# A change to a kernel

A Trainium2 kernel in raw Bass. Each change is traced through the code before it is run; then its result is given, and at the end why.

## The inputs

From the reference program:

~~~python
D_MODEL = 1024
BATCH = 1
SEQ = 128
DEPTH = 2
DEC_BATCH = 1
DEC_SEQ = 512
PAST_LEN = 128
GRID_W = 64
N_EVEN = (DEPTH + 1) // 2
N_ODD = DEPTH // 2
EPS = 1e-6
Q_BLOCK = 128
ROPE_BASE = 10000.0
B_HEADS = 8
B_KV_HEADS = 2
B_HEAD_DIM = 64
A_HEADS = 4
A_QK_DIM = 64
A_V_DIM = 128
A_CHUNK = 64
EVEN_IN = B_HEADS * B_HEAD_DIM + 2 * B_KV_HEADS * B_HEAD_DIM + A_HEADS * (2 * A_QK_DIM + 2 * A_V_DIM) + 4 * A_HEADS
EVEN_MIX = B_HEADS * B_HEAD_DIM + A_HEADS * A_V_DIM
C_HEADS = 8
C_Q_LORA = 384
C_KV_LORA = 256
C_NOPE = 64
C_ROPE = 32
C_V = 64
D_RNN = 512
RG_BLOCKS = 8
RG_BW = D_RNN // RG_BLOCKS
RG_C = 8.0
CONV_W = 4
CONV_LEFT = 2
ODD_IN = C_Q_LORA + C_KV_LORA + C_ROPE + 2 * D_RNN
ODD_MIX = C_HEADS * C_V + D_RNN
N_EXPERTS = 16
EXPERT_FF = 512
EC_CAPACITY = 2
kernel_name = 'hybrid_diffusion_prefix_step'
~~~

The reference program's inputs, by name, type and shape:

~~~text
x_prompt: float32 [1, 128, 1024]
x_sample: float32 [1, 512, 1024]
state_mlstm_C: float32 [1, 1, 2, 4, 64, 128]
state_mlstm_n: float32 [1, 1, 2, 4, 64]
state_mlstm_m: float32 [1, 1, 2, 4]
cache_gqa_k: float32 [1, 1, 128, 2, 64]
cache_gqa_v: float32 [1, 1, 128, 2, 64]
cache_mla_ckv: float32 [1, 1, 128, 256]
cache_mla_krope: float32 [1, 1, 128, 32]
state_rglru_h: float32 [1, 1, 2, 512]
c: float32 [1, 1024]
c_ctx: float32 [1024]
norm1_w: float32 [2, 1024]
norm2_w: float32 [2, 1024]
final_norm_w: float32 [1024]
ada_w: float32 [2, 1024, 6144]
ada_b: float32 [2, 6144]
ev_w_in: float32 [1, 1024, 2320]
ev_w_out: float32 [1, 1024, 1024]
gqa_q_norm: float32 [1, 64]
gqa_k_norm: float32 [1, 64]
mlstm_gate_b: float32 [1, 16]
mlstm_norm_w: float32 [1, 512]
od_w_in: float32 [1, 1024, 1696]
od_w_out: float32 [1, 1024, 1024]
mla_q_norm: float32 [1, 384]
mla_kv_norm: float32 [1, 256]
mla_w_uq: float32 [1, 384, 768]
mla_w_ukv: float32 [1, 256, 1024]
rg_conv_w: float32 [1, 4, 512]
rg_conv_b: float32 [1, 512]
rg_wa: float32 [1, 2, 8, 64, 64]
rg_ba: float32 [1, 2, 512]
rg_wx: float32 [1, 2, 8, 64, 64]
rg_bx: float32 [1, 2, 512]
rg_lambda: float32 [1, 2, 512]
router_w: float32 [2, 1024, 16]
exp_w_gate: float32 [2, 16, 1024, 512]
exp_w_up: float32 [2, 16, 1024, 512]
exp_w_down: float32 [2, 16, 512, 1024]
~~~

## The kernel

This version passes the check below. Parts that the changes do not touch are left out, as marked.

~~~python
import itertools
import math
from contextlib import ExitStack
import concourse.bass as bass
from concourse import mybir
F32 = mybir.dt.float32
F32R = mybir.dt.float32r
U32 = mybir.dt.uint32
I32 = mybir.dt.int32
BF16 = mybir.dt.bfloat16
ALU = mybir.AluOpType
ACT = mybir.ActivationFunctionType
AX = mybir.AxisListType
P = 128
# ... lines 15 to 17 left out
NT = NS + NP
TILES = NT // P
ST = NS // P
PT = ST
EPS = 1e-6
BH, BKV, BD = 8, 2, 64
AH, AQ, AV = 4, 64, 128
EVEN_IN = BH * BD + 2 * BKV * BD + AH * (2 * AQ + 2 * AV) + 4 * AH
C_QB, C_KB, C_VB = 0, BH * BD, (BH + BKV) * BD
C_QA = C_VB + BKV * BD
C_KA = C_QA + AH * AQ
C_VA = C_KA + AH * AQ
C_OA = C_VA + AH * (AV + 1)
C_GA = C_OA + AH * AV
PROJ_W = C_GA + 4 * AH
# ... lines 33 to 41 left out
class Steps:
    def __init__(self, eng, sem):
        self.eng, self.sem, self.n = eng, sem, 0
    def __call__(self, ins):
        self.n += 1
        ins.then_inc(self.sem, 1)
# ... lines 48 to 50 left out
    def link(self, ins):
        self(ins)
        self.wait()
# ... lines 54 to 68 left out
def build(nc, A, O):
    ctx = ExitStack()
    with ctx:
# ... lines 72 to 92 left out
        xT = sb("xT", [P, KD, NT])
        xr = sb("xr", [P, TILES, D])
        proj = sb("proj", [P, TILES, PROJ_W])
        ident = sb("ident", [P, P])
        small = sb("small", [P, 640])
        hold = sb("hold", [P, 2, D])
        psum = ctx.enter_context(nc.psum_tensor("psum", [P, 8, 512], F32))
        def bank(n, w=512):
            return psum[:, n, 0:w]
# ... lines 102 to 138 left out
        def start(after_rows):
            s = {n: sem("m_" + n) for n in ("consts", "bias", "cT", "silu", "done", "own", "rows", "stored")}
            s_in = [sem(f"m_in{k}") for k in range(KD)]
            bufs = [projf[:, 2048 * i:2048 * (i + 1)] for i in range(5)] + mod_buf
            with nc.Block("start") as block:
                @block.sync
                def _(sp):
                    sp.dma_start(c_rows[0:KD, :], A["c"].rearrange("a (k p) -> (a k) p", p=P)).then_inc(s["consts"], 16)
                    sp.dma_start(c_rows[KD:2 * KD, :], A["c_ctx"].rearrange("(k p) -> k p", p=P)).then_inc(s["consts"], 16)
                    sp.dma_start(ident[:, :], A["ident"]).then_inc(s["consts"], 16)
# ... lines 149 to 158 left out
                def _(pe):
                    pe.wait_ge(s["consts"], 16 * 3)
                    pe.transpose(bank(0)[:, 0:2 * KD], c_rows[0:2 * KD, :], ident[0:2 * KD, 0:2 * KD]).then_inc(s["cT"], 1)
# ... lines 162 to 171 left out
                def _(dve):
                    own = Steps(dve, s["own"])
                    dve.wait_ge(s["bias"], 16 * GRP)
# ... lines 175 to 178 left out
        NCUT = len(FRONT_CUTS)
# ... lines 180 to 224 left out
        def col(kind, d, t, h=0, n=1):
            at = 32 * d + AH * t + h
            return cols[:, kind, at:at + n]
        def values_of(t, lo=0, n=AH):
            return proj[:, t, C_VA + 129 * lo:C_VA + 129 * (lo + n)].rearrange("p (h e) -> p h e", e=AV + 1)
        def front(x_in, w_in):
            s = {n: sem("f0_" + n) for n in ("mods", "mods_ctx", "gb", "ssq", "root", "own", "mown", "scaled", "xm", "turned", "copied", "mm", "act", "dve",
# ... lines 232 to 237 left out
            shift, scale, nw = spots[0:4:2], spots[1:4:2], spots[4]
            junk = psum[:, 6:8, :].rearrange("p a n -> p (a n)")
            ssq, rstd = small[:, 0:TILES], small[:, 8:8 + TILES]
# ... lines 241 to 243 left out
            weights = [front_weight(i) for i in range(NCUT)]
# ... lines 245 to 283 left out
            with nc.Block("front") as block:
                @block.sync
                def _(sp):
                    def mods(cond, done):
                        for j in range(2):
                            sp.dma_start((shift, scale)[j][cond], mod_rows[0, cond:cond + 1, j * D:(j + 1) * D].to_broadcast([P, D])).then_inc(done, 16)
                    def weight(i):
                        sp.wait_ge(s["mm"], TILES * (i - 1))
                        sp.dma_start(weights[i][0], weights[i][3]).then_inc(w_in[i], 16)
                    def rope_tables():
                        sp.wait_ge(s["turned"], 2 * TILES)
# ... lines 295 to 298 left out
                    def late_loads():
                        sp.wait_ge(s["mm"], 4 * TILES)
                        st, sn = A["state_mlstm_C"][0, 0], A["state_mlstm_n"][0, 0]
                        for r in range(2):
                            for d in range(2):
                                sp.dma_start(carry[r * 64:r * 64 + 64, d, :, 0:AV], st[d, r::2].rearrange("j d e -> d j e")).then_inc(s["late"], 16)
                                with nc.allow_non_contiguous_dma(reason="256 words"):
                                    sp.dma_start(carry[r * 64:r * 64 + 64, d, :, AV:AV + 1], sn[d, r::2].rearrange("j (d e) -> d j e", e=1)).then_inc(s["late"], 16)
# ... lines 307 to 339 left out
                    sp.dma_start(O[5][0, 0].rearrange("s h d -> s (h d)"), proj[:, PT, C_KB:C_KB + P]).then_inc(s["out"], 16)
                    sp.dma_start(O[6][0, 0].rearrange("s h d -> s (h d)"), proj[:, PT, C_VB:C_VB + P]).then_inc(s["out"], 16)
# ... lines 342 to 346 left out
                def _(pe):
# ... lines 348 to 363 left out
                    def turn(n):
                        pe.wait_ge(s["xm"], n + 1)
                        for h in range(2):
# ... lines 367 to 370 left out
                            mm.then_inc(s["turned"], 1)
# ... lines 372 to 399 left out
                    def group(g):
# ... lines 401 to 417 left out
                        else:
                            pe.wait_ge(s["act"], act_done(3 * TILES + t))
                            pe.wait_ge(s["dve"], dve_done(3 * TILES + t))
                            for j in range(2):
                                mm = pe.transpose(bank(b)[:, j * P:(j + 1) * P], proj[:, t, C_KA + j * P:C_KA + (j + 1) * P], ident[:, :])
# ... lines 423 to 435 left out
                def _(act):
                    own = Steps(act, s["aown"])
                    def root(t):
                        act.wait_ge(x_in[t], 16)
                        act.activation(junk, xr[:, t, :], ACT.Square, accum_out=ssq[:, t:t + 1]).then_inc(s["ssq"], 1)
                        act.wait_ge(s["ssq"], t + 1)
                        act.activation(rstd[:, t:t + 1], ssq[:, t:t + 1], ACT.Sqrt, scale=1.0 / D, bias=EPS).then_inc(s["root"], 1)
                    def weights_high(i):
                        raw, high = weights[i][0:2]
# ... lines 445 to 447 left out
                        for k in range(0, KD, 2):
                            act.activation(high[:, k:k + 2, :], raw[:, k:k + 2, :], ACT.Copy).then_inc(s["whigh"], 1)
                    def evict(n):
# ... lines 451 to 455 left out
                        if i == 0:
                            ins = act.activation(proj[:, t, C_OA + 256:C_OA + 512], src[:, 0:256], ACT.Sigmoid)
                        elif i < 3:
                            ins = act.activation(proj[:, t, 512 * (i - 1):512 * i], src, ACT.Copy)
                        elif i == 3:
                            act.activation(proj[:, t, C_KA:C_KA + 256], src[:, 0:256], ACT.Copy, scale=AQ ** -0.5).then_inc(s["half"], 1)
                            ins = act.activation(values_of(t, 0, 2)[:, :, 0:AV], src[:, 256:512].rearrange("p (h e) -> p h e", e=AV), ACT.Copy)
                        else:
                            act.activation(values_of(t, 2, 2)[:, :, 0:AV], src[:, 0:256].rearrange("p (h e) -> p h e", e=AV), ACT.Copy).then_inc(s["half"], 1)
                            ins = act.activation(proj[:, t, C_OA:C_OA + 256], src[:, 256:512], ACT.Sigmoid)
                        ins.then_inc(s["act"], 1)
                    def gate(step):
                        if step == 1:
                            act.wait_ge(s["gL"], 2)
                            own.link(act.activation(g_b[0:GR], g_f[0:GR], ACT.Abs))
                            own.link(act.activation(g_b[0:GR], g_b[0:GR], ACT.Exp, scale=-1.0))
                            act.activation(g_b[0:GR], g_b[0:GR], ACT.Ln, bias=1.0).then_inc(s["gB"], 1)
                        elif step == 3:
                            act.wait_ge(s["gM"], 2)
                            act.activation(g_w1[0:GR], g_m[0:GR], ACT.Exp, scale=-1.0, bias=mp52[0:GR]).then_inc(s["gE"], 1)
                            act.activation(g_en[0:GR], g_en[0:GR], ACT.Exp, scale=-1.0).then_inc(s["gE"], 1)
                            act.activation(g_wk[0:GR], g_a[0:GR], ACT.Exp, bias=nme[0:GR]).then_inc(s["gE"], 1)
                    def group(g):
# ... lines 479 to 481 left out
                        if what == "q":
                            act.wait_ge(s["group"], g + 1)
                            act.activation(qT[:, :, tok], bank(b).rearrange("p (j c) -> p j c", j=4), ACT.Copy).then_inc(s["g_act"], 1)
                        elif what == "mk":
                            act.wait_ge(s["group"], g + 1)
                            act.activation(mkT[:, :, tok], bank(b, 256).rearrange("p (j c) -> p j c", j=2), ACT.Copy).then_inc(s["g_act"], 1)
                    for t in range(TILES):
                        root(t)
                    weights_high(0)
                    for what, n in plan:
                        if what == "turn":
                            for h in range(2):
                                act.wait_ge(s["turned"], 2 * n + h + 1)
                                act.activation(xTh[:, 4 * h:4 * h + 4, n * P:(n + 1) * P], bank(4 + h).rearrange("p (k c) -> p k c", k=4),
                                               ACT.Copy).then_inc(s["copied"], 1)
# ... lines 497 to 502 left out
                        elif what == "norm_a":
# ... lines 504 to 507 left out
                            act.activation(roped[:, n % 2, :], proj[:, n, 0:640], ACT.Square).then_inc(s["sq"], 1)
                            act.wait_ge(s["hsum"], n + 1)
                            act.activation(hroot[:, 10 * n:10 * n + 10], hsum[:, 10 * n:10 * n + 10], ACT.Sqrt, scale=1.0 / BD, bias=EPS).then_inc(s["hroot"], 1)
# ... lines 511 to 513 left out
                def _(dve):
                    own = Steps(dve, s["own"])
                    mown = Steps(dve, s["mown"])
                    def scale_rows(t):
                        if t in (0, ST):
# ... lines 519 to 521 left out
                            own(dve.scalar_tensor_tensor(out=scale[t // ST], in0=scale[t // ST], scalar=1.0, in1=nw, op0=ALU.add, op1=ALU.mult))
                        dve.wait_ge(s["root"], t + 1)
                        own.link(dve.reciprocal(rstd[:, t:t + 1], rstd[:, t:t + 1]))
                        if t >= 2:
                            dve.wait_ge(s["turned"], 2 * (t - 1))
                        dve.scalar_tensor_tensor(out=xm[:, t % 2, :], in0=xr[:, t, :], scalar=rstd[:, t:t + 1],
                                                 in1=scale[t // ST], op0=ALU.mult, op1=ALU.mult).then_inc(s["scaled"], 1)
                    def weights_low(i):
                        raw, high, low = weights[i][0:3]
# ... lines 531 to 533 left out
                    def evict(n):
# ... lines 535 to 539 left out
                        if i == 0:
# ... lines 541 to 543 left out
                            ins = dve.tensor_tensor(graw[:, :, t, :], src[:, 256:272].rearrange("p (k h) -> p k h", h=AH), gate_b.rearrange("p (k h) -> p k h", h=AH), ALU.add)
                        elif i < 3:
                            ins = dve.tensor_copy(proj[:, t, 512 * (i - 1):512 * i], src)
                        else:
                            dve.tensor_scalar(proj[:, t, C_KA:C_KA + 256], src[:, 0:256], AQ ** -0.5, None, ALU.mult).then_inc(s["half"], 1)
                            ins = dve.tensor_copy(values_of(t, 0, 2)[:, :, 0:AV], src[:, 256:512].rearrange("p (h e) -> p h e", e=AV))
                        ins.then_inc(s["dve"], 1)
                    def gate(step):
# ... lines 552 to 583 left out
                            dve.sem_inc(s["S"], 1)
                        elif step == 3:
                            dve.wait_ge(s["mp"], 1)
                            own.link(dve.tensor_tensor(tmp5[0:GR], onehot_step[0:GR], psum[0:GR, 5, 16:21], ALU.mult))
                            own.link(dve.tensor_reduce(mp52[0:GR], tmp5[0:GR], AX.X, ALU.add))
# ... lines 589 to 607 left out
                    def norm_b(t):
# ... lines 609 to 611 left out
                        own.link(dve.reciprocal(r, r))
                        qk = proj[:, t, 0:640]
# ... lines 614 to 622 left out
                    def norm_c(t):
                        if t < ST:
                            dve.wait_ge(s["rot"], 4 * (t + 1))
                            own(dve.tensor_tensor(paired(t), by_group(roped[:, t % 2, 0:512]), by_group(turned_q[:, t % 2, 0:512]), ALU.add))
                            own.link(dve.tensor_tensor(proj[:, t, 512:640], roped[:, t % 2, 512:640], turned_q[:, t % 2, 512:640], ALU.add))
# ... lines 628 to 645 left out
                    for what, n in plan:
                        if what == "turn":
                            for h in range(2):
                                dve.wait_ge(s["copied"], 2 * n + h + 1)
# ... lines 650 to 659 left out
                        elif what == "norm_a":
                            dve.wait_ge(s["sq"], n + 1)
                            dve.tensor_reduce(hsum[:, 10 * n:10 * n + 10], heads(roped[:, n % 2, :]), AX.X, ALU.add).then_inc(s["hsum"], 1)
# ... lines 663 to 668 left out
                        elif what == "piece" and n % KD == KD - 1:
                            c = pieces[n][0]
                            dve.wait_ge(s["used"], n + 1)
                            dve.wait_ge(s[f"bias{c % 2}"], 16 * GRP * (n // KD // 2 + 1))
# ... lines 673 to 675 left out
                def _(pool):
# ... lines 677 to 686 left out
                    pool.memset(proj[:, :, C_VA + AV:C_VA + AH * (AV + 1):AV + 1], 1.0).then_inc(s["ones"], 1)
                    pool.wait_ge(s["tabs"], 16 * 6)
                    pool.tensor_copy(pick, pick_raw).then_inc(s["pick"], 1)
                    for t in range(ST):
# ... lines 691 to 693 left out
                        x = proj[:, t, 0:640].rearrange("p (h a u i) -> p h a u i", a=2, u=2, i=16)
                        o = turned_q[:, t % 2, :].rearrange("p (h a u i) -> p h a u i", a=2, u=2, i=16)
                        sn = tabs[:, t, 1, :].rearrange("p (a u i) -> p a u i", a=2, u=2)
                        for u in range(2):
                            for a in range(2):
                                pool.tensor_tensor(o[:, :, a, u, :], x[:, :, a, 1 - u, :], sn[:, a, u, :].unsqueeze(1).to_broadcast([P, 10, 16]), ALU.mult).then_inc(s["rot"], 1)
                    pool.wait_ge(s["roped"], TILES)
                    pool.memset(kT[1][0:64, :], 0.0).then_inc(s["zero"], 1)
                    pool.wait_ge(s["mm"], 4 * TILES)
                    pool.memset(kT[0][64:P, :], 0.0).then_inc(s["zero"], 1)
                    pool.wait_ge(s["late"], 16 * 11)
                    pool.wait_ge(s["zero"], 4)
                    pool.tensor_copy(identb[:, :], ident[:, :]).then_inc(s["bits"], 1)
                    pool.tensor_copy(maskb[:, :, :], masks).then_inc(s["bits"], 1)
# ... lines 708 to 714 stand in the diff
            KW = s2(4, AH, AQ)
            QW = s2(2, AH * AQ)
            mq1 = s2(2, 2, NS)
            sq = s2(512)
            w = num_w
            dn = small[:, 0:8]
            ssq, rs = small[:, 32:52], small[:, 64:84]
            HA = proj[:, :, C_VA:C_VA + AH * AV]
            OA = proj[:, :, C_OA:C_OA + AH * AV]
            def turn_of(d, i):
                return i if d == 0 else ST - 1 - i
            steps = [(d, i) for i in range(ST) for d in range(2)]
            sums = steps[:-2] + [(0, ST), (1, ST)]
            def tile_of(d, i):
                return PT if i == ST else turn_of(d, i)
            def state(d, i):
                return carry[:, d] if i == 0 else CS[:, d, i - 1]
            order = [PT, 0, 1, 2, 3]
            CARRIED = len(steps) - 2
            with nc.Block("mlstm") as block:
                @block.gpsimd
                def _(pool):
                    for n, (d, i) in enumerate(steps):
# ... lines 738 to 740 left out
                        pool.tensor_tensor(QW[:, n % 2, :].rearrange("p (h d) -> p h d", d=AQ), proj[:, t, C_QA:C_QA + AH * AQ].rearrange("p (h d) -> p h d", d=AQ),
                                           col(1, d, t, 0, AH).unsqueeze(2).to_broadcast([P, AH, AQ]), ALU.mult).then_inc(s["qw"], 1)
                    for t in range(TILES):
                        pool.tensor_tensor(OA[:, t], OA[:, t], w, ALU.mult).then_inc(s["ow"], 1)
                @block.tensor
                def _(pe):
# ... lines 747 to 757 left out
                    def turn_query(n):
# ... lines 759 to 761 left out
                        for j in range(2):
                            mm = pe.transpose(bank(2 + n % 2)[:, j * P:(j + 1) * P], QW[:, n % 2, j * P:(j + 1) * P], ident[:, :])
                        mm.then_inc(s["qt"], 1)
                    def bounds(i, d):
                        t = order[i]
                        if i:
                            pe.wait_ge(s["E"], 2 * (i - 1) + d + 1)
                        pe.matmul(bank(2 + d).rearrange("p (i n) -> p i n", i=4), identb[:, :], maskb[:, d, :].unsqueeze(1).to_broadcast([P, 4, P]),
                                  start=True, stop=False, skip_group_check=True)
                        for n in range(4):
                            r, j = n // 2, n % 2
                            mm = pe.matmul(psum[:, 2 + d, n * P:(n + 1) * P], pick[0:64 + GR, 32 * d + AH * t + 2 * j + r:32 * d + AH * t + 2 * j + r + 1].to_broadcast([64 + GR, P]), nm_r[0:64 + GR, :],
                                           start=False, stop=(n == 3), skip_group_check=True)
                        mm.then_inc(s["mask"], 1)
                    def scores(i):
                        tok = slice(order[i] * P, (order[i] + 1) * P)
                        if i:
                            pe.wait_ge(s["W"], 2 * i)
                        for j in range(2):
                            for r in range(2):
                                mm = pe.matmul(psum[:, r, j * P:(j + 1) * P], mkT[r * 64:r * 64 + 64, j, tok],
                                               mqT[r * 64:r * 64 + 64, j, tok], start=True, stop=True)
                        mm.then_inc(s["st"], 1)
                    def from_state(i, d):
                        t = order[i]
                        for j in range(2):
                            for r in range(2):
                                pe.matmul(psum[:, 4 + 2 * d + r, j * 129:(j + 1) * 129], mq1[r * 64:r * 64 + 64, d, j, t * P:(t + 1) * P],
                                          state(d, turn_of(d, t))[r * 64:r * 64 + 64, j, :], start=(j == 0), stop=False, skip_group_check=True)
                    def from_tile(i, d):
                        t = order[i]
                        pe.wait_ge(s["W"], 2 * i + d + 1)
                        for j in range(2):
                            for r in range(2):
                                mm = pe.matmul(psum[:, 4 + 2 * d + r, j * 129:(j + 1) * 129], E[:, i % 2, d, 2 * r + j, :],
# ... lines 797 to 825 stand in the diff
                @block.scalar
                def _(act):
                    def exponent(i, d):
                        t = order[i]
                        act.wait_ge(s["mask"], 2 * i + d + 1)
                        if i >= 2:
                            act.wait_ge(s["out"], 2 * (i - 2) + d + 1)
                        for n in range(4):
                            r, j = n // 2, n % 2
# ... lines 835 to 841 stand in the diff
                            cp = act.activation(HA[:, order[i], h * AV:(h + 1) * AV], psum[:, 4 + r, j * 129:j * 129 + AV], ACT.Copy, scale=dn[:, n:n + 1])
                        cp.then_inc(s["fwd"], 1)
                    def squares(i):
                        act.wait_ge(s["both"], i + 1)
                        if i:
                            act.wait_ge(s["ssq"], i)
                        act.activation(sq, HA[:, order[i]], ACT.Square).then_inc(s["sq"], 1)
                    for n, (d, i) in enumerate(steps):
# ... lines 850 to 869 stand in the diff
                    def weigh_keys(u):
                        d, i = sums[u]
                        t = tile_of(d, i)
                        if u >= 4:
                            dve.wait_ge(s["upd"], u - 3)
                        dve.tensor_tensor(KW[:, u % 4], proj[:, t, C_KA:C_KA + AH * AQ].rearrange("p (h d) -> p h d", d=AQ),
                                          col(3, d, t, 0, AH).unsqueeze(2).to_broadcast([P, AH, AQ]), ALU.mult).then_inc(s["kw"], 1)
                    def next_state(u):
                        d, i = sums[u]
                        dve.wait_ge(s["upd"], u + 1)
                        if i == ST:
                            dve.tensor_copy(carryp[:, d].rearrange("p j e -> p (j e)"), bank(4 + u % 4, 258)).then_inc(s["carry"], 1)
                            return
                        if u >= 2:
                            dve.wait_ge(s["carry"], u - 1)
                        for j in range(2):
                            ins = dve.scalar_tensor_tensor(out=state(d, i + 1)[:, j, :], in0=state(d, i)[:, j, :], scalar=dec[:, j, 5 * d + tile_of(d, i):5 * d + tile_of(d, i) + 1],
                                                           in1=bank(4 + u % 4)[:, j * 129:(j + 1) * 129], op0=ALU.mult, op1=ALU.add)
                            if j == 0:
                                own(ins)
                        ins.then_inc(s["carry"], 1)
                    def weights(i, d):
                        dve.wait_ge(s["st"], i + 1)
# ... lines 893 to 912 stand in the diff
                            h = 2 * j + r
                            dst = HA[:, t, h * AV:(h + 1) * AV]
                            ins = dve.scalar_tensor_tensor(out=dst, in0=psum[:, 6 + r, j * 129:j * 129 + AV], scalar=dn[:, 4 + n:5 + n], in1=dst,
# ... lines 916 to 946 stand in the diff
                    for d in range(2):
                        for r in range(2):
                            sp.dma_start(O[2][0, 0, d, r::2].rearrange("j d e -> d j e"), carryp[r * 64:r * 64 + 64, d, :, 0:AV]).then_inc(s["h"], 16)
                            with nc.allow_non_contiguous_dma(reason="words"):
                                sp.dma_start(O[3][0, 0, d, r::2].rearrange("j (d e) -> d j e", e=1), carryp[r * 64:r * 64 + 64, d, :, AV:AV + 1]).then_inc(s["h"], 16)
                    with nc.allow_non_contiguous_dma(reason="words"):
                        sp.dma_start(O[4][0, 0].rearrange("d (h e) -> (d h) e", e=1), mn8[0:8]).then_inc(s["h"], 16)
                    sp.wait_ge(s["h"], 16 * 9)
        def attention(name, heads, scale, q_of, k_of, v_of, slots, tmp, extra=None):
            s = {n: sem(f"{name}_{n}") for n in ("s", "max", "p", "sum", "n", "na", "t", "c0", "c1", "o", "out", "own")}
            extra = extra or {}
            NB = 4
# ... lines 959 to 966 left out
            def scores(u):
                b = 2 * (u % 2)
                return psum[:, b:b + 2, 0:HALF] if wide[u] else psum[:, b, 0:P]
# ... lines 970 to 979 left out
            with nc.Block(name) as block:
# ... lines 981 to 985 left out
                def _(pe):
                    def turn(u):
# ... lines 988 to 992 left out
                        for j in range(TILES if wide[u] else 1):
                            mm = pe.transpose(psum[:, 4 + j // 4, (j % 4) * P:(j % 4 + 1) * P], Pb[:, u % NB, j * P:(j + 1) * P], ident[:, :])
                        mm.then_inc(s["t"], 1)
                    def values(pair):
# ... lines 997 to 1005 left out
                        for r in range(2):
                            h = 2 * pair + r
                            mm = pe.matmul(psum[64 * r:64 * r + 64, 7, 0:P], v_of(h, PT, 0), ctxT[:, h % 4, :], start=True, stop=True)
# ... lines 1009 to 1029 left out
                def _(dve):
                    if "vector" in extra:
                        extra["vector"](dve)
                    own = Steps(dve, s["own"])
                    def take(pair):
                        dve.wait_ge(s["o"], pair + 1)
                        dve.tensor_copy(xT[:, pair, 0:NS], psum[:, 6, :]).then_inc(s["out"], 1)
                        dve.tensor_copy(xT[:, pair, NS:NT], psum[:, 7, 0:P]).then_inc(s["out"], 1)
                    for i in range(N + NB - 1):
                        if i < N:
                            dve.wait_ge(s["s"], i + 1)
                            own.link(dve.tensor_reduce(mx[:, i % NB:i % NB + 1], scores(i), AX.XY if wide[i] else AX.X, ALU.max))
                            if i >= NB:
                                dve.wait_ge(s["p"], i - NB + 1)
                            dve.tensor_scalar(nb[:, i % NB:i % NB + 1], mx[:, i % NB:i % NB + 1], -scale, None, ALU.mult).then_inc(s["max"], 1)
                        if 1 <= i <= N:
# ... lines 1046 to 1049 left out
                            dve.reciprocal(rr[:, u % NB:u % NB + 1], rsum[:, u % NB:u % NB + 1]).then_inc(s["sum"], 1)
# ... lines 1051 to 1066 left out
                def _(act):
                    if "scalar" in extra:
                        extra["scalar"](act)
                    for i in range(N + NB - 1):
                        if i < N:
# ... lines 1072 to 1074 left out
                            act.activation(rows(i), scores(i), ACT.Exp, bias=nb[:, i % NB:i % NB + 1], scale=scale,
                                           accum_out=rsum[:, i % NB:i % NB + 1]).then_inc(s["p"], 1)
                        if 1 <= i <= N and by_act(i - 1):
                            u = i - 1
                            act.wait_ge(s["sum"], u + 1)
                            act.activation(Pb[:, u % NB, :], Pb[:, u % NB, :], ACT.Copy, scale=rr[:, u % NB:u % NB + 1]).then_inc(s["na"], 1)
                        if i >= NB - 1:
# ... lines 1082 to 1084 left out
                            if wide[u]:
                                if t == 0 and h >= NSL:
                                    act.wait_ge(s["o"], (h - NSL) // 2 + 1)
                                act.activation(slots[h % NSL][:, 4, t * P:(t + 1) * P], psum[:, 5, 0:P], ACT.Copy).then_inc(s["c1"], 1)
# ... lines 1089 to 1122 left out
        PLACE_OF = {w: m for m, w in enumerate(EXPERT_ORDER)}
        NSLOT, NHIGH, HW = 8, 6, 2048
        SLOT_AT = (4, 5, 2, 3, 0, 1, 6, 7)
        span_of = {n: place[n] for n in ("ring", "xT", "xr")}
        assert span_of["xT"] == span_of["ring"] + 4 * 6 * 4096 and span_of["xr"] == span_of["xT"] + 4 * KD * NT
        wraw = [nc.alloc_sbuf_tensor_at(f"wraw{i}", [P, 4096], F32, offset=place["ring"] + 4 * 4096 * SLOT_AT[i]) for i in range(NSLOT)]
        wlow = [nc.alloc_sbuf_tensor_at(f"wlow{i}", [P, 4096], F32R, offset=place["ring"] + 4 * 4096 * SLOT_AT[i]) for i in range(NSLOT)]
        def load_weights(sp, l, m, ready):
            n, e = EXPERT_ORDER[m]
            src = A[EXPERT_W[n]][l, e].rearrange("(p k) n -> p (k n)", p=P)
            sp.dma_start(wraw[m % NSLOT][:, :], src).then_inc(ready[m % NSLOT], 16)
        def expert_semaphores(l):
            return [sem(f"x{l}_w{i}") for i in range(NSLOT)]
        def out_and_route(l, early, ready):
            s = {n: sem(f"o{l}_{n}") for n in ("mods", "mm", "gx", "x", "sq", "root", "own", "xm", "turned", "copied",
# ... lines 1138 to 1150 left out
            ssq, rstd, mxs, sums = small[:, 0:5], small[:, 8:13], small[:, 16:21], small[:, 24:29]
            lg = (bank(7)[:, 0:ST * NE], bank(2)[:, 0:NE])
            affb = (psum[0:NE, 6, :], psum[0:NE, 3, 0:P])
            trunk = (slice(0, ST), slice(PT, TILES))
            with nc.Block(f"out_{l}") as block:
                @block.sync
                def _(sp):
# ... lines 1158 to 1163 left out
                    for m in range(2):
                        load_weights(sp, l, m, ready)
                    for t in range(TILES):
# ... lines 1167 to 1170 left out
                        if t == PT:
                            sp.wait_ge(s["mm"], 2 * TILES)
                            for m in range(2, 6):
                                load_weights(sp, l, m, ready)
# ... lines 1175 to 1178 left out
                def _(pe):
# ... lines 1180 to 1194 left out
                    def turn(t):
                        pe.wait_ge(s["xm"], t + 1)
                        for h in range(2):
                            if t >= 1:
                                pe.wait_ge(s["copied"], 2 * (t - 1) + h + 1)
                            for k in range(4):
                                mm = pe.transpose(bank(4 + h)[:, k * P:(k + 1) * P], xm[:, t % 2, (4 * h + k) * P:(4 * h + k + 1) * P], ident[:, :])
                            mm.then_inc(s["turned"], 1)
                    def logits(t):
                        pe.wait_ge(s["copied"], 2 * t + 2)
                        dst = lg[0][:, t * NE:(t + 1) * NE] if t < ST else lg[1]
                        for k in range(KD):
                            mm = pe.matmul(dst, xT[:, k, t * P:(t + 1) * P], rw[:, k, :], start=(k == 0), stop=(k == KD - 1))
                        mm.then_inc(s["lg"], 1)
                    def turn_affinities(c):
                        pe.wait_ge(s["aff"], c + 1)
                        for t in range(trunk[c].start, trunk[c].stop):
                            mm = pe.transpose(affb[c][:, (t % ST) * P:(t % ST + 1) * P], soft[:, t, :], ident[:, :])
# ... lines 1213 to 1222 left out
                    product(PT, 0)
                    turn(ST - 1)
                    logits(ST - 1)
                    product(PT, 1)
                    turn_affinities(0)
                    turn(PT)
                    logits(PT)
                    turn_affinities(1)
                    pe.wait_ge(s["top"], 1)
                    pe.transpose(bank(4)[0:CAP, 0:NE], idxf[0:NE, :], ident[0:NE, 0:NE])
                    pe.transpose(bank(4)[0:CAP, NE:2 * NE], vals[0:NE, :], ident[0:NE, 0:NE]).then_inc(s["it"], 1)
                @block.vector
                def _(dve):
                    own = Steps(dve, s["own"])
# ... lines 1237 to 1243 left out
                    def norm(t):
                        dve.wait_ge(s["root"], t + 1)
                        own.link(dve.reciprocal(rstd[:, t:t + 1], rstd[:, t:t + 1]))
                        if t >= 2:
                            dve.wait_ge(s["turned"], 2 * (t - 1))
# ... lines 1249 to 1302 left out
                    dve.wait_ge(s["root"], PT + 1)
                    own.link(dve.reciprocal(rstd[:, PT:TILES], rstd[:, PT:TILES]))
                    dve.wait_ge(s["turned"], 2 * (PT - 1))
                    dve.wait_ge(s[f"row{PT % 2}"], 16 * (PT // 2))
# ... lines 1307 to 1320 left out
                def _(pool):
# ... lines 1322 to 1325 left out
                    for h in range(2):
# ... lines 1327 to 1329 left out
                        pool.tensor_tensor(xr[:, PT, half], xr[:, PT, half], g2[:, h, :], ALU.add).then_inc(s["x"], 1)
                    pool.wait_ge(s["recip"], 1)
                    pool.tensor_tensor(xm[:, PT % 2, :], xm[:, PT % 2, :], mods[:, 1, 0, :], ALU.add).then_inc(s["xm"], 1)
                @block.scalar
                def _(act):
                    def root(t):
                        act.wait_ge(s["x"], 2 * (t + 1))
                        act.activation(junk, xr[:, t, :], ACT.Square, accum_out=ssq[:, t:t + 1]).then_inc(s["sq"], 1)
                        act.wait_ge(s["sq"], t + 1)
                        act.activation(rstd[:, t:t + 1], ssq[:, t:t + 1], ACT.Sqrt, scale=1.0 / D, bias=EPS).then_inc(s["root"], 1)
                    def turn_copy(t):
                        for h in range(2):
                            act.wait_ge(s["turned"], 2 * t + h + 1)
                            if h == 0:
                                act.wait_ge(s["mm"], 2 * t + 2)
                            act.activation(xT[:, 4 * h:4 * h + 4, t * P:(t + 1) * P], bank(4 + h).rearrange("p (k c) -> p k c", k=4), ACT.Copy).then_inc(s["copied"], 1)
                    def exponent(c):
                        act.wait_ge(s["mx"], c + 1)
                        act.activation(soft[:, trunk[c]], soft[:, trunk[c]], ACT.Exp).then_inc(s["ex"], 1)
                    def rows_high(t):
                        if t >= 2:
                            act.wait_ge(s["mm"], 2 * (t - 1))
                        act.activation(xh[:, t % 2], xT[:, :, t * P:(t + 1) * P], ACT.Copy).then_inc(s["xhigh"], 1)
                    rows_high(0)
                    act.wait_ge(early["w"], 16)
                    for q in range(4):
                        act.activation(wv_high[:, 2 * q:2 * q + 2, :], wv[:, 2 * q:2 * q + 2, :], ACT.Copy).then_inc(s["whigh"], 1)
# ... lines 1357 to 1364 left out
                    for h in range(2):
                        act.wait_ge(s["mm"], 2 * PT + h + 1)
                        act.activation(g2[:, h, :], bank((2 * PT + h) % 4), ACT.Copy).then_inc(s["pt"], 1)
# ... lines 1368 to 1380 left out
        def experts(l, ready, following, x_in):
            s = {n: sem(f"x{l}_{n}") for n in ("g2", "gat0", "gat1", "xT", "xH", "xL", "hs", "hid", "hT", "hH", "hL",
# ... lines 1383 to 1401 left out
            with nc.Block(f"experts_{l}") as block:
# ... lines 1403 to 1422 left out
                def _(pool):
                    def gather(e):
                        if e >= 2:
                            pool.wait_ge(s["xT"], 2 * (e - 1))
# ... lines 1427 to 1445 left out
                def _(pe):
                    def turn(e):
# ... lines 1448 to 1450 left out
                        for h in range(2):
                            for k in range(4):
                                mm = pe.transpose(bank(h)[:, k * CAP:(k + 1) * CAP], xg[0:CAP, e % 2, 4 * h + k::KD], ident[0:CAP, 0:CAP])
                            mm.then_inc(s["xT"], 1)
# ... lines 1455 to 1509 left out
                def _(act):
                    def weights_high(m):
                        act.wait_ge(ready[m % NSLOT], 16 * (m // NSLOT + 1))
                        for h in range(2):
                            if m >= 3:
                                act.wait_ge(s["mm"] if h else s["half"], m - 2)
                            act.activation(high_of(m, h), raw_of(m, h), ACT.Copy).then_inc(s["high"], 1)
                    def turn_high(e):
                        if e:
                            act.wait_ge(s["mm"], PLACE_OF[1, e - 1] + 1)
                        for h in range(2):
                            act.wait_ge(s["xT"], 2 * e + h + 1)
                            act.activation(xgT[:, 0, 4 * h:4 * h + 4, :], bank(h)[:, 0:4 * CAP].rearrange("p (k c) -> p k c", k=4), ACT.Copy).then_inc(s["xH"], 1)
# ... lines 1523 to 1527 left out
                    def hidden_high(e):
# ... lines 1529 to 1531 left out
                        act.activation(hidT[:, 0], bank(6)[:, 0:FB * CAP].rearrange("p (k c) -> p k c", k=FB), ACT.Copy).then_inc(s["hH"], 1)
                    def weigh(e):
# ... lines 1534 to 1536 left out
                        for c in range(2):
                            act.activation(ye[0:CAP, c * 512:(c + 1) * 512], bank(4 + c)[0:CAP, :], ACT.Copy, scale=gate[:, e:e + 1]).then_inc(s["ys"], 1)
# ... lines 1539 to 1558 left out
                    for c in range(2):
                        part = slice(c * 512, (c + 1) * 512)
                        act.wait_ge(s["last"], c + 1)
                        act.activation(y_high[0:CAP, part], y_last[0:CAP, part], ACT.Copy).then_inc(s["lasthigh"], 1)
                @block.vector
                def _(dve):
# ... lines 1565 to 1603 left out
                    for c in range(2):
                        part = slice(c * 512, (c + 1) * 512)
                        dve.scalar_tensor_tensor(out=y_last[0:CAP, part], in0=bank(4 + c)[0:CAP, :], scalar=gate[:, NE - 1:NE], in1=g2[0:CAP, part],
                                                 op0=ALU.mult, op1=ALU.mult).then_inc(s["last"], 1)
# ... lines 1608 to 1653 left out
        def odd_ahead():
# ... lines 1655 to 1677 left out
            def vector_before(dve):
                own = Steps(dve, s["own"])
# ... lines 1680 to 1682 left out
                for c in range(2):
                    scale = par[:, 2 * KD * c + KD:2 * KD * (c + 1)]
# ... lines 1685 to 1691 left out
        def odd_front(x_in):
# ... lines 1693 to 1696 left out
            ssq, rstd = small[:, 0:TILES], small[:, 8:8 + TILES]
# ... lines 1698 to 1739 left out
            with nc.Block("odd_front") as block:
# ... lines 1741 to 1896 left out
                def _(act):
                    own = Steps(act, s["aown"])
                    def root(t):
# ... lines 1900 to 1926 left out
                    def sigmoids(f):
                        if f == 1:
                            act.wait_ge(s["sc"], 16)
                        for d in range(2):
                            for kind in range(2):
# ... lines 1932 to 1935 left out
                                bias = parcol(("rg_ba", "rg_bx")[kind], 4 * d + f)
# ... lines 1937 to 1958 left out
                    for what, n in plan:
# ... lines 1960 to 1966 left out
                        elif what == "apply":
# ... lines 1968 to 1971 left out
                            for k in range(4, KD):
                                ins = act.activation(xm[:, n % 2, k * P:(k + 1) * P], bank(5 + 2 * (n % 2))[:, (k - 4) * P:(k - 3) * P], ACT.Identity,
                                                     scale=par[:, c + KD + k:c + KD + k + 1], bias=par[:, c + k:c + k + 1])
# ... lines 1975 to 2027 left out
                def _(dve):
                    own = Steps(dve, s["own"])
                    def apply(t):
# ... lines 2031 to 2034 left out
                        for k in range(4):
                            ins = dve.tensor_scalar(xm[:, t % 2, k * P:(k + 1) * P], bank(4 + 2 * (t % 2))[:, k * P:(k + 1) * P],
# ... lines 2037 to 2114 left out
                            dve.tensor_tensor(xr[:, n, :], xr[:, n, :], psum[:, SEL_BANK[n]:SEL_BANK[n] + 2, :].rearrange("p a n -> p (a n)"), ALU.add).then_inc(s["add"], 1)
# ... lines 2116 to 2167 left out
        def final_norm(x_in):
# ... lines 2169 to 2171 left out
            ssq, rstd = small[:, 0:TILES], small[:, 8:8 + TILES]
# ... lines 2173 to 2200 left out
                        dve.tensor_tensor(xr[:, t, :], xr[:, t, :], psum[:, SEL_BANK[t]:SEL_BANK[t] + 2, :].rearrange("p a n -> p (a n)"), ALU.add).then_inc(s["add"], 1)
# ... lines 2202 to 2235 left out
        ready = expert_semaphores(0)
# ... lines 2237 to 2247 left out
        ready = expert_semaphores(1)
# ... lines 2249 to 2297 left out
~~~

## The check

Each version is built for the chip and then run in the instruction-level simulator with its race detector on. The run must end, and the outputs must be finite and agree with the reference within bounds. A version can fail by a data race, a semaphore race, a deadlock, NaN or inf, wrong values, a read of memory that it has not written, or a refusal by the build. The simulator fills memory that was never written with NaN and refuses most reads of bytes that still belong to an earlier tile. The race detector takes semaphore waits and drains, with what follows from them, as order. Queue order serves between TensorE's matmuls and transposes, except in the row-tile case below; on another engine it does not order a compute instruction's write after an earlier compute instruction's read, whatever the distance. It also counts as data races, when nothing orders them, two engines on one PSUM bank and 32-partition quadrant, reads included; two matmuls from different row tiles of one tiling mode into one bank and quadrant; and two Pool instructions in which different Q7 cores both read or both write the same 16 partitions, the cores being counted from each operand's start partition. A wait on an engine's compute instruction covers its earlier compute instructions. Most reads of SBUF or PSUM bytes last written under another tensor's name are refused, padding included.

## Change 1, to the kernel above

~~~diff
--- before.py
+++ after.py
@@ -708,7 +708,7 @@
         def mlstm():
             s = {n: sem("ml_" + n) for n in ("kw", "upd", "carry", "qw", "qt", "qc", "ow",
                                              "mask", "E", "st", "W", "inter", "out", "own", "dn", "fwd", "both", "sq", "ssq", "root",
-                                             "ready", "turned", "copied", "h")}
+                                             "last_root", "ready", "turned", "copied", "h")}
             s2 = Carve(ringf)
             E = s2(2, 2, 4, P)
             CS = s2(2, ST - 1, 2, AV + 1)
@@ -797,29 +797,35 @@
                                                values_of(t)[:, 2 * j + r, :], start=(t == PT and j == 0), stop=(j == 1), skip_group_check=True)
                         mm.then_inc(s["out"], 1)
                     def turn(n):
+                        t = order[n]
                         pe.wait_ge(s["ready"], n + 1)
                         if n >= 4:
                             pe.wait_ge(s["copied"], n - 3)
                         for k in range(4):
-                            mm = pe.transpose(bank(n % 4)[:, k * P:(k + 1) * P], HA[:, n, k * P:(k + 1) * P], ident[:, :])
+                            mm = pe.transpose(bank(n % 4)[:, k * P:(k + 1) * P], HA[:, t, k * P:(k + 1) * P], ident[:, :])
                         mm.then_inc(s["turned"], 1)
                     for u in range(len(sums)):
                         add_sum(u)
                         turn_query(u)
                     pe.wait_ge(s["qc"], len(steps))
+                    bounds(0, 0)
+                    bounds(0, 1)
+                    scores(0)
                     for i, t in enumerate(order):
-                        bounds(i, 0)
-                        bounds(i, 1)
-                        scores(i)
+                        if i + 1 < TILES:
+                            bounds(i + 1, 0)
                         if i == 0:
                             pe.wait_ge(s["carry"], len(sums))
                         else:
                             pe.wait_ge(s["fwd"], i)
+                            from_state(i, 0)
+                        from_tile(i, 0)
+                        if i + 1 < TILES:
+                            bounds(i + 1, 1)
+                            scores(i + 1)
+                        if i:
                             pe.wait_ge(s["both"], i)
-                        for d in range(2):
-                            if t != PT:
-                                from_state(i, d)
-                        from_tile(i, 0)
+                            from_state(i, 1)
                         from_tile(i, 1)
                     for n in range(TILES):
                         turn(n)
@@ -835,7 +841,7 @@
                             ex = act.activation(E[:, i % 2, d, n, :], psum[:, 2 + d, n * P:(n + 1) * P], ACT.Exp, bias=col(0, d, t, 2 * j + r))
                         ex.then_inc(s["E"], 1)
                     def forward(i):
-                        act.wait_ge(s["dn"], i + 1)
+                        act.wait_ge(s["dn"], 2 * i + 1)
                         for n in range(4):
                             r, j = n // 2, n % 2
                             h = 2 * j + r
@@ -850,20 +856,23 @@
                         t = turn_of(d, i)
                         act.wait_ge(s["qt"], n + 1)
                         act.activation(mq1[:, d, :, t * P:(t + 1) * P], bank(2 + n % 2, 256).rearrange("p (j c) -> p j c", j=2), ACT.Copy).then_inc(s["qc"], 1)
+                    exponent(0, 0)
+                    exponent(0, 1)
                     for i in range(TILES):
-                        exponent(i, 0)
-                        if i:
-                            forward(i - 1)
-                        exponent(i, 1)
-                        if i:
-                            squares(i - 1)
-                    forward(TILES - 1)
-                    squares(TILES - 1)
+                        if i + 1 < TILES:
+                            exponent(i + 1, 0)
+                        if i == TILES - 1:
+                            act.wait_ge(s["ssq"], i)
+                            act.activation(rs[:, 0:4 * i], ssq[:, 0:4 * i], ACT.Sqrt, scale=1.0 / AV, bias=EPS).then_inc(s["root"], 1)
+                        forward(i)
+                        if i + 1 < TILES:
+                            exponent(i + 1, 1)
+                        squares(i)
                     act.wait_ge(s["ssq"], TILES)
-                    act.activation(rs, ssq, ACT.Sqrt, scale=1.0 / AV, bias=EPS).then_inc(s["root"], 1)
-                    for n in range(TILES):
+                    act.activation(rs[:, 4 * TILES - 4:4 * TILES], ssq[:, 4 * TILES - 4:4 * TILES], ACT.Sqrt, scale=1.0 / AV, bias=EPS).then_inc(s["last_root"], 1)
+                    for n, t in enumerate(order):
                         act.wait_ge(s["turned"], n + 1)
-                        act.activation(xT[:, 4:8, n * P:(n + 1) * P], bank(n % 4).rearrange("p (k c) -> p k c", k=4), ACT.Copy).then_inc(s["copied"], 1)
+                        act.activation(xT[:, 4:8, t * P:(t + 1) * P], bank(n % 4).rearrange("p (k c) -> p k c", k=4), ACT.Copy).then_inc(s["copied"], 1)
                 @block.vector
                 def _(dve):
                     own = Steps(dve, s["own"])
@@ -893,20 +902,21 @@
                         dve.wait_ge(s["E"], 2 * i + d + 1)
                         e4 = E[:, i % 2, d].rearrange("p (r j) n -> p r (j n)", r=2)
                         dve.tensor_tensor(e4, e4, psum[:, 0:2, 0:2 * P], ALU.mult).then_inc(s["W"], 1)
-                    def normalise(i):
+                    def divisors(i, d):
                         t = order[i]
-                        dve.wait_ge(s["out"], 2 * i + 2)
-                        if i:
+                        dve.wait_ge(s["out"], 2 * i + d + 1)
+                        if i and d == 0:
                             dve.wait_ge(s["fwd"], i)
-                        d8 = psum[:, 4:8, 0:258].rearrange("p b (j e) -> p b j e", e=129)[:, :, :, AV]
-                        d4 = d8.rearrange("p (d r) j -> p d r j", d=2)
-                        dn4 = dn.rearrange("p (d r j) -> p d r j", d=2, r=2)
-                        for d in range(2):
-                            neg = dve.scalar_tensor_tensor(out=dn4[:, d], in0=d4[:, d], scalar=-1.0, in1=col(2, d, t, 0, AH).rearrange("p (j r) -> p r j", r=2),
-                                                           op0=ALU.mult, op1=ALU.max)
-                        own.link(neg)
-                        own.link(dve.tensor_tensor(dn.rearrange("p (b j) -> p b j", j=2), dn.rearrange("p (b j) -> p b j", j=2), d8, ALU.max))
-                        dve.reciprocal(dn, dn).then_inc(s["dn"], 1)
+                        d4 = psum[:, 4 + 2 * d:6 + 2 * d, 0:258].rearrange("p r (j e) -> p r j e", e=129)[:, :, :, AV]
+                        own4 = dn[:, 4 * d:4 * d + 4]
+                        dn4 = own4.rearrange("p (r j) -> p r j", r=2)
+                        own.link(dve.scalar_tensor_tensor(out=dn4, in0=d4, scalar=-1.0, in1=col(2, d, t, 0, AH).rearrange("p (j r) -> p r j", r=2),
+                                                          op0=ALU.mult, op1=ALU.max))
+                        own.link(dve.tensor_tensor(dn4, dn4, d4, ALU.max))
+                        dve.reciprocal(own4, own4).then_inc(s["dn"], 1)
+                    def backward(i):
+                        t = order[i]
+                        dve.wait_ge(s["dn"], 2 * i + 2)
                         dve.wait_ge(s["fwd"], i + 1)
                         for n in range(4):
                             r, j = n // 2, n % 2
@@ -916,31 +926,44 @@
                                                            op0=ALU.mult, op1=ALU.add)
                         ins.then_inc(s["both"], 1)
                     def reduce(i):
-                        t = order[i]
                         dve.wait_ge(s["sq"], i + 1)
-                        dve.tensor_reduce(ssq[:, 4 * t:4 * t + 4], sq.rearrange("p (h d) -> p h d", d=AV), AX.X, ALU.add).then_inc(s["ssq"], 1)
+                        dve.tensor_reduce(ssq[:, 4 * i:4 * i + 4], sq.rearrange("p (h d) -> p h d", d=AV), AX.X, ALU.add).then_inc(s["ssq"], 1)
                     for u in range(4):
                         weigh_keys(u)
                     for u in range(len(sums)):
                         next_state(u)
                         if u + 4 < len(sums):
                             weigh_keys(u + 4)
-                    for i in range(TILES):
-                        weights(i, 0)
-                        weights(i, 1)
-                        if i:
-                            reduce(i - 1)
-                        normalise(i)
-                    reduce(TILES - 1)
-                    dve.wait_ge(s["root"], 1)
-                    own.link(dve.reciprocal(rs, rs))
-                    for t in range(TILES):
-                        dve.wait_ge(s["ow"], t + 1)
+                    def gated(n):
+                        t = order[n]
                         for h in range(AH):
                             sl = slice(h * AV, (h + 1) * AV)
-                            ins = dve.scalar_tensor_tensor(out=HA[:, t, sl], in0=HA[:, t, sl], scalar=rs[:, 4 * t + h:4 * t + h + 1], in1=OA[:, t, sl],
+                            ins = dve.scalar_tensor_tensor(out=HA[:, t, sl], in0=HA[:, t, sl], scalar=rs[:, 4 * n + h:4 * n + h + 1], in1=OA[:, t, sl],
                                                            op0=ALU.mult, op1=ALU.mult)
                         ins.then_inc(s["ready"], 1)
+                    last = TILES - 1
+                    weights(0, 0)
+                    weights(0, 1)
+                    for i in range(last):
+                        divisors(i, 0)
+                        weights(i + 1, 0)
+                        divisors(i, 1)
+                        backward(i)
+                        weights(i + 1, 1)
+                        reduce(i)
+                    divisors(last, 0)
+                    dve.wait_ge(s["root"], 1)
+                    own.link(dve.reciprocal(rs[:, 0:4 * last], rs[:, 0:4 * last]))
+                    dve.wait_ge(s["ow"], TILES)
+                    gated(0)
+                    divisors(last, 1)
+                    backward(last)
+                    for n in range(1, last):
+                        gated(n)
+                    reduce(last)
+                    dve.wait_ge(s["last_root"], 1)
+                    own.link(dve.reciprocal(rs[:, 4 * last:4 * TILES], rs[:, 4 * last:4 * TILES]))
+                    gated(last)
                 @block.sync
                 def _(sp):
                     sp.wait_ge(s["carry"], len(sums))
~~~

### Trace

1. The hunks, in order.
- Semaphores: adds `last_root`.
- PE `turn(n)`: reads `HA[:, order[n]]`, banks 0-3.
- PE loop: `bounds`/`scores` run one tile ahead (banks 2-3, 0-1); the `fwd` and `both` waits are split per direction (banks 4-5, 6-7).
- ACT `forward`: waits `dn >= 2i+1`.
- ACT loop: `exponent` runs one tile ahead; Sqrt is split into `rs[0:16]` and `rs[16:20]`; the `xT` copy is indexed by `order`.
- DVE: `normalise` becomes `divisors(i, d)` and `backward(i)`; `dn` rises twice per tile.
- DVE `reduce`: `ssq` indexed by `i`; new `gated(n)`, new loop and tail.

2. Queues, with TILES=5, ST=4, order=[4,0,1,2,3]. B=bounds, S=scores, T=from_tile, X=exponent, W=weights, D=divisors.
PE: B00 B01 S0; per i: B(i+1,0), wait `carry` or `fwd>=i`, state(i,0), T(i,0), B(i+1,1), S(i+1), `both>=i`, state(i,1), T(i,1).
ACT: X00 X01; per i: X(i+1,0), [root at i=4], forward(i), X(i+1,1), squares(i).
DVE: W00 W01; per i<4: D(i,0) W(i+1,0) D(i,1) backward(i) W(i+1,1) reduce(i).

3. Does each count still name one instruction? `mask`: B00, B01, B10, B11 gives 2i+d+1. `E`: X00, X01, X10, X11, the same. `W`: W00, W01, W10, W11. `out`: T00, T01, T10. `dn`: D00=1, D01=2, D10=3, so `forward(i)` waiting 2i+1 gets D(i,0) and `backward(i)` waiting 2i+2 gets D(i,1). Each semaphore has one incrementing engine, and `root` and `last_root` are each raised once.

4. Can trip i=0 complete? PE: B10 needs `E>=1` (X00, after `mask` 1). T00 needs `W>=1` (W00: `st` 1, `E` 1). B11 needs `E>=2`. S1 needs `W>=2` (W01). Next on PE is T01, which needs `W>=2`. DVE: D00 needs `out` 1. W10 needs `st>=2` (S1, issued before T01 and independent of D) and `E>=3` (X10, `mask` 3). D01 needs `out` 2. `backward(0)` needs `fwd` 1; `forward(0)` follows X10 and needs `dn` 1. W11 needs `E>=4`: X11 follows `forward(0)` and needs `mask` 4. `squares(0)` needs `both` 1, then `reduce(0)` needs `sq` 1. Every wait has an earlier producer.

5. Trip i=1. PE: B20 needs `E>=3`; `fwd>=1`; T10 needs `W>=3` (W10); B21 needs `E>=4`; S2 needs `W>=4`. W11 sits after `backward(0)`, which needs only T01 and `forward(0)`. `both>=1` is then met. ACT: X20 follows `squares(0)` and waits `out >= 2*(2-2)+0+1 = 1`. D10 follows `reduce(0)` and needs `out` 3, `fwd` 1. W20 needs `st` 3. No cycle forms, and i=2, 3 have the same shape.

6. The tail. ACT at i=4 waits `ssq>=4`: `reduce(3)` needs `squares(3)`, which needs `backward(3)`, all earlier. DVE: D40, `root` 1, `gated(0)`, D41 (T41 needs `W>=10` from W41 and `both>=4`), `backward(4)` needs `fwd` 5. `forward(4)` follows the root and needs `dn` 9 from D40. `squares(4)`, `reduce(4)`, `last_root` and `gated(4)` follow. `turn(4)` needs `copied>=1`; ACT reaches the copies after `last_root`, whose `ssq>=5` does not depend on any turn. The run ends.

7. Banks 0-1. S(i+1) overwrites what W(i,0) and W(i,1) read; `pe.wait_ge(s["W"], 2 * i)` with argument i+1 is 2i+2, after W(i,1). `turn(0)` writes bank 0 after T41 waited `W>=10`. ACT reads these banks only after `turned`.

8. Banks 2-3. B(i+1,d) waits `E >= 2i+d+1`, which is X(i,d), the reader of bank 2+d. B00 follows `pe.wait_ge(s["qc"], len(steps))`. `turn(2)` and `turn(3)` come after `W>=10`, which implies `E>=10`.

9. Banks 4-5: do two engines meet? The Trainium skill, "PSUM — Partial Sum Buffer", says any two engines on one bank and quadrant collide, reads included. `d4` now spans only banks `4+2d..5+2d`. D(i,0) waits `out >= 2i+1`. `forward(i)` waits for the reciprocal of D(i,0), which follows its PSUM reads. `from_state(i,0)` waits `fwd>=i`, which covers `forward(i-1)` and through `dn` also D(i-1,0). T00 follows `carry >= len(sums)` = 8, the last `next_state` read. The chain PE, DVE, ACT, PE is fully ordered.

10. Banks 6-7. Only DVE reads them, in D(i,1) and `backward(i)`. `from_state(i,1)` waits `both>=i`. The accumulation groups keep their flags: `from_state` has `start=(j == 0)`, `from_tile` has `start=(t == PT and j == 0)`. Between state(i,d) and T(i,d) nothing is issued, and B and S clear bits of banks 0-3 only. `if i` equals the old `t != PT`, since order[0] is PT.

11. `E[:, i % 2, d]`. X(i+2,d) overwrites the slot that T(i,d) reads and W(i,d) rewrites. `act.wait_ge(s["out"], 2 * (i - 2) + d + 1)` covers T, and T waited for W. That holds one tile ahead as well.

12. `dn`, the same-engine question. D(i,0) writes `dn[0:4]`, read by `forward(i-1)`: `dve.wait_ge(s["fwd"], i)` closes it. D(i,1) writes `dn[4:8]`, which `backward(i-1)` read on DVE; queue order does not order that write. D(i,1) waits `out >= 2i+2`, T(i,1) follows `pe.wait_ge(s["both"], i)`, and `both` rises on the last instruction of `backward(i-1)`, so the order comes through PE. Inside `divisors` two `own.link` calls separate the three dependent instructions, and `backward` waits on `dn` for the reciprocal. The layout `4d + 2r + j` matches the old `(d r j)`. One PSUM input per instruction, as required.

13. `HA`, which overlays `values_of(t)`. `forward(i)` writes tile t columns `C_VA..C_VA+512` after only `dn >= 2i+1`, hence after T(i,0). T(i,1) also reads `values_of(t)[:, 2 * j + r, :]`, which is `proj[:, t, C_VA:C_VA+516]`, the same bytes. In the old code `dn >= i+1` implied `out >= 2i+2`, covering both directions. Does any other wait of ACT cover T(i,1) before `forward(i)`? At i=0 ACT has waited `mask` 3 (B10, issued before T00) and `dn` 1, which carries `out` 1 only. T01 is issued after B11 and S1 and waits only `W>=2`. At i=2, X30 waits `out>=3` and `mask` 7, and D20 carries `out` 5; T21 raises 6. Nothing orders the ACT write of `HA[:, 4, 0:128]` with the PE read of those values in T01, and the pair is unordered on every trip.

14. Remaining places. `sq`: `squares(i)` waits `ssq>=i`. The roots read `ssq[0:16]` and `ssq[16:20]` after counts 4 and 5; `rs[4n+h]` matches `ssq[4i..]`. `gated(n)` follows `root`, which covers `squares(0..3)`; `gated(4)` follows `last_root`. `ow >= 5` covers every `OA` tile. `ready` rises in order n, matching `turn(n)`. These close.

15. Weighing. The build has no new illegal operand and the waits form no cycle. The one fault is step 13: `forward(i)` overwrites the value columns while T(i,1) may still read them, with no semaphore path in either direction on any schedule. Wrong values could follow, but the detector meets the unordered pair first, at i=0. The forecast is a data race on `proj`.

Verdict before the run: it fails with a data race (chance of passing: 3 in 100).

### Result

The version failed with a data race.

~~~text
RaceCondition: Single-core race (core 0)
WRITE(proj) without proper synchronization with prior op READ(proj) which is PE instruction #972, but this WRITE is only synchronized with PE instructions through #962.
Prior Instruction I-2196 :  PE Matmult wait:S[ml_W]>=2 out=[dt.float32@psum_set+3072:[[4096, 128], [1, 129]]] in=[dt.float32@proj_set+10576:[[11620, 128], [1, 129]], dt.float32@ring_set+512:[[24576, 128], [1, 128]]] start_tensor_calc=True stop_tensor_calc=False tile_size=(128, 128) tile_position=(0, 0) 
Current Instruction I-2391 : ACT Activation wait:S[ml_dn]>=1 out=[dt.float32@proj_set+10576:[[11620, 128], [1, 128]]] in=[dt.float32@psum_set+2048:[[4096, 128], [1, 128]], 0, dt.float32@small_set:[[640, 128], [1, 1]], 0] func=ActivationFunctionType.Copy 
~~~

## Trying a fix

Step 13 found this fault. PE #972, I-2196, is T01 (`ml_W` >= 2, bank 6) reading `proj` at +10576; I-2391 is the first `forward(0)` copy, writing there after `ml_dn` >= 1. Its PE knowledge ends at #962. `forward` needs `out >= 2i+2`.

~~~diff
--- before.py
+++ after.py
@@ -843,4 +843,5 @@
                     def forward(i):
                         act.wait_ge(s["dn"], 2 * i + 1)
+                        act.wait_ge(s["out"], 2 * i + 2)
                         for n in range(4):
                             r, j = n // 2, n % 2
~~~

`out >= 2i+2` names T(i,1), the last reader of the value columns, so every `forward(i)` write follows it. No cycle arises: T(i,1) needs W(i,1), X(i,1) and `both >= i`, all issued ahead of `forward(i)`. The next `out` increment, T(i+1,0), follows `fwd >= i+1`, so the count is safe. The split `dn` counts stay. A second fault hidden behind the first remains the main risk. Chance of passing: 90 in 100.

The patched version passed the check.

The run confirms that `out >= 2 * i + 2` orders T(i,1) before the copies of `forward(i)`, without a deadlock; the patched version was not run on a chip. This cures the fault. It gives up the overlap of `forward(i)` with T(i,1), keeping the other splits. Raising the wait on `dn` to `2 * i + 2` is another place, not run; it would also hold `forward(i)` behind `divisors(i, 1)`.

## Why change 1 failed

A write must have a semaphore path from every earlier read of its bytes on another engine; the check's race detector asks for it. Before the change `dve.wait_ge(s["out"], 2 * i + 2)` in `normalise` supplied it through `dn`. The Trainium skill, "Trainium Architecture — The Big Picture", says engines synchronize only through semaphores, so a chip could feed overwritten values into direction 1, depending on timing (not run).

The trace in hindsight. Step 13 decided it and holds. Step 2 assumed TILES=5 and ST=4 without printed `NS` and `NP`; the row of 11620 = 5·2324 elements confirms TILES, and the printed `order = [PT, 0, 1, 2, 3]` with `PT = ST` then gives ST. Steps 8 and 9 rested in part on `add_sum` and the waits of `turn_query`, which are left out. Step 10 is incomplete where it names only D(i,1) and `backward(i)` as readers of banks 6-7: `next_state` reads `bank(4 + u % 4)` there too, and the wait for `carry >= len(sums)`, ahead of T01 on PE, orders those reads. The patched version keeps the order of every queue and every wait of this change and adds one wait. Its pass agrees, in the simulator, with the deadlock reasoning of steps 4 to 6 and the closures in steps 7 to 12 and 14. The trace named no second fault, and the run showed none.

To carry over. When a wait that covered two consumers is split so that a step starts after the first, check whether that step's output overlays a buffer that the second consumer still reads; resolve aliases such as `HA` and `values_of` to column ranges.
